# A change to a kernel

A Trainium2 kernel in Tile. Each change is traced through the code before it is run; then its result is given, and at the end why.

## The inputs

From the reference program:

~~~python
D_MODEL = 2048
BATCH = 1
SEQ = 256
DEPTH = 2
HEAD_DIM = 128
N_HEADS_TOTAL = D_MODEL // HEAD_DIM
N_HEADS_C = N_HEADS_TOTAL // 4
N_HEADS_A = (N_HEADS_TOTAL - N_HEADS_C) // 2
N_HEADS_B = N_HEADS_TOTAL - N_HEADS_C - N_HEADS_A
DIFF_QK_DIM = HEAD_DIM // 2
WIDTH_A = N_HEADS_A * HEAD_DIM
WIDTH_B = N_HEADS_B * HEAD_DIM
WIDTH_C = N_HEADS_C * HEAD_DIM
MIX_WIDTH = WIDTH_A + WIDTH_B + WIDTH_C
IN_COLS = 3 * WIDTH_A + 3 * WIDTH_B + 2 * WIDTH_C
DILATION_PATTERNS = ((128, 1), (512, 4), (2048, 16))
BLK = 128
CHUNK = 128
ROPE_THETA = 500000.0
ROPE_FRACTION = 4
FFN_DIM = 5632
CONV_WIDTH = 3
EPS = 1e-6
kernel_name = "hybrid_dilated_diff_sgu_convffn"
_first_inputs = setup_inputs
_narrow_inputs = setup_inputs
~~~

The reference program's inputs, by name, type and shape:

~~~text
x: float32 [1, 256, 2048]
norm_mix: float32 [2, 2048]
w_in: float32 [2, 2048, 5632]
lambda_q1: float32 [2, 64]
lambda_k1: float32 [2, 64]
lambda_q2: float32 [2, 64]
lambda_k2: float32 [2, 64]
diff_subln: float32 [2, 128]
sgu_ln_g: float32 [2, 512]
sgu_ln_b: float32 [2, 512]
sgu_w: float32 [2, 4, 128, 128]
sgu_b: float32 [2, 4, 128]
w_out: float32 [2, 2048, 2048]
norm_ffn: float32 [2, 2048]
w_up: float32 [2, 2048, 11264]
conv_w: float32 [2, 3, 11264]
conv_b: float32 [2, 11264]
w_down: float32 [2, 5632, 2048]
norm_final: float32 [2048]
~~~

## The kernel

This version passes the check below.

~~~python
import math
from collections import defaultdict
from contextlib import ExitStack
import numpy as np
import concourse.bass as bass
import concourse.tile as tile
from concourse import mybir
from concourse._compat import with_exitstack
F32 = mybir.dt.float32
F32R = mybir.dt.float32r
AF = mybir.ActivationFunctionType
ALU = mybir.AluOpType
D = 2048
S = 256
L = 2
NA, NB, NC_ = 6, 6, 4
FFN = 5632
EPS = 1e-6
KT = D // 128
FT = FFN // 128
GROUPS = (16, 16, 12)
NEG = -1.0e30
COL = {"qa": 0, "ka": 768, "va": 1536, "qb": 2304, "kb": 3072, "vb": 3840, "u": 4608, "v": 5120}
UNITS = [
    ("V", "vb", 0, 512), ("V", "vb", 512, 256),
    ("H", "b", 0), ("V", "va", 0, 512),
    ("H", "b", 1), ("V", "va", 512, 256),
    ("H", "b", 2), ("H", "a", 0), ("H", "b", 3), ("V", "v", 0, 512),
    ("H", "b", 4), ("H", "a", 1), ("H", "b", 5),
    ("H", "a", 2), ("H", "a", 3), ("H", "a", 4), ("H", "a", 5),
    ("U", 0), ("U", 1),
]
MIX = [("b", h) for h in range(NB)] + [("a", h) for h in range(NA)] + [("c", h) for h in range(NC_)]
MIX_ROW = {"a": 0, "b": NA * 128, "c": (NA + NB) * 128}
def in_blocks():
    out = []
    for u in UNITS:
        if u[0] == "V":
            c0, n = COL[u[1]] + u[2], u[3]
            kk = 2048 // n
            out += [("V", c0, n, k, kk) for k in range(0, KT, kk)]
        elif u[0] == "H":
            out += [("T", COL["q" + u[1]] + 128 * u[2]), ("T", COL["k" + u[1]] + 128 * u[2])]
        else:
            out += [("T", COL["u"] + 256 * u[1]), ("T", COL["u"] + 256 * u[1] + 128)]
    return out
@with_exitstack
def trunk(ctx, tc, x, w_in, w_out, w_up, w_dn, w_dn3, gains, subln, lam_v, ln, sgu_w, sgu_b, conv, rope, amask, bmask,
          ident_d, out):
    nc = tc.nc
    MM = nc.tensor.matmul
    ACT = nc.scalar.activation
    TT = nc.vector.tensor_tensor
    STT = nc.vector.scalar_tensor_tensor
    PTT = nc.gpsimd.tensor_tensor
    const = ctx.enter_context(tc.tile_pool(name="const", bufs=1))
    lay = ctx.enter_context(tc.tile_pool(name="lay", bufs=1))
    big = ctx.enter_context(tc.tile_pool(name="big", bufs=1))
    wr_p = ctx.enter_context(tc.tile_pool(name="wr", bufs=3))
    wh_p = ctx.enter_context(tc.tile_pool(name="wh", bufs=3))
    wl_p = ctx.enter_context(tc.tile_pool(name="wl", bufs=3))
    tmp = ctx.enter_context(tc.tile_pool(name="tmp", bufs=2))
    vp = ctx.enter_context(tc.tile_pool(name="vp", bufs=1))
    pp = ctx.enter_context(tc.tile_pool(name="pp", bufs=2, space=bass.MemoryType.PSUM))
    sp = ctx.enter_context(tc.tile_pool(name="sp", bufs=2, space=bass.MemoryType.PSUM))
    tp = ctx.enter_context(tc.tile_pool(name="tp", bufs=2, space=bass.MemoryType.PSUM))
    xT = big.tile([128, KT, S], F32, name="xT")
    hH = big.tile([128, KT, S], F32R, name="hH")
    hL = big.tile([128, KT, S], F32R, name="hL")
    gH = big.tile([128, KT, S], F32R, name="gH")
    gL = big.tile([128, KT, S], F32R, name="gL")
    gain_t = const.tile([128, 2 * L + 1, KT], F32, name="gain_t")
    subln_t = const.tile([128, L], F32, name="subln_t")
    nlam = const.tile([128, L], F32, name="nlam")
    am = const.tile([128, 384], F32, name="am")
    bm = const.tile([128, 256], F32, name="bm")
    ident = const.tile([128, 128], F32, name="ident")
    ones = const.tile([128, 128], F32, name="ones")
    eps_t = const.tile([128, 1], F32, name="eps_t")
    kz = [[const.tile([128, S], F32, name=f"kz{i}{j}") for j in range(2)] for i in range(2)]
    accs = {}
    rstd_b = const.tile([128, S], F32, name="rstd_b")
    rstd_t = const.tile([128, 2], F32, name="rstd_t")
    blocks = []
    for l in range(L):
        for i in range(len(in_blocks())):
            blocks.append(w_in[l, i])
        for i in range(16):
            blocks.append(w_out[l, i])
        f0 = 0
        for g, n in enumerate(GROUPS):
            for i in range(2 * f0, 2 * (f0 + n)):
                blocks.append(w_up[l, i])
            for i in range(16):
                blocks.append(w_dn[l, g, i] if n == 16 else w_dn3[l, i])
            f0 += n
    NBLK = len(blocks)
    raw, wH, wL = {}, {}, {}
    def load(i, part=None):
        if i >= NBLK:
            return
        n = blocks[i].shape[-1]
        if i not in raw:
            raw[i] = wr_p.tile([128, 2048], F32, tag="raw", name="raw")
        c = slice(0, n) if part is None else part
        nc.sync.dma_start(out=raw[i][:, c], in_=blocks[i][:, c])
    def split(i, part=None):
        if i >= NBLK:
            return
        n = blocks[i].shape[-1]
        r = raw[i]
        if i not in wH:
            wH[i] = wh_p.tile([128, 2048], F32R, tag="wh", name="wh")
            wL[i] = wl_p.tile([128, 2048], F32R, tag="wl", name="wl")
        c = slice(0, n) if part is None else part
        nc.scalar.copy(wH[i][:, c], r[:, c])
        TT(wL[i][:, c], r[:, c], wH[i].bitcast(F32)[:, c], op=ALU.subtract)
        if c.stop == n:
            raw.pop(i)
            load(i + 3)
    pe_q, ev_q, lo_q, post_q = (defaultdict(list) for _ in range(4))
    cur = [0]
    def boundary():
        b = cur[0]
        for q in (pe_q, ev_q, lo_q):
            for f in q.pop(b, []):
                f()
        split(b + 3)
        for f in post_q.pop(b, []):
            f()
        cur[0] = b + 1
    def three(ps, wh, wl, ah, al, start, stop, flip=False):
        trip = ((wh, ah), (wh, al), (wl, ah))
        for j, (a, b) in enumerate(trip):
            if flip:
                a, b = b, a
            MM(ps, lhsT=a, rhs=b, start=start and j == 0, stop=stop and j == 2)
    def prep1(l_idx, e):
        g = gain_t[:, l_idx, e:e + 1]
        ACT(hH[:, e, :], xT[:, e, :], AF.Copy, scale=g)
        STT(hL[:, e, :], in0=xT[:, e, :], scalar=g, in1=hH.bitcast(F32)[:, e, :], op0=ALU.mult, op1=ALU.subtract)
    def prep(l_idx, d, first, sq=True):
        xs = xT[:, d:d + 2, :]
        for e in (d, d + 1):
            prep1(l_idx, e)
        if sq:
            squares(xs, first)
    def squares(xs, first):
        if first:
            accs[0] = tmp.tile([128, 2, S], F32, tag="e", name="acc")
            ACT(accs[0], xs, AF.Square)
        else:
            sq = tmp.tile([128, 2, S], F32, tag="sh", name="sq")
            ACT(sq, xs, AF.Square)
            PTT(accs[0], accs[0], sq, op=ALU.add)
    def norm_pe(tok):
        ps = tp.tile([128, 512], F32, tag="t", name="nps")
        for j in range(2):
            MM(ps[:, :S], lhsT=ones, rhs=accs[0][:, j, :], start=j == 0, stop=j == 1)
        if tok:
            for t in range(2):
                for j in range(2):
                    MM(ps[:, S + 2 * t:S + 2 * t + 1], lhsT=accs[0][:, j, 128 * t:128 * t + 128], rhs=ones[:, :1],
                       start=j == 0, stop=j == 1)
        return ps
    def norm_post(ps, tok):
        sd = tmp.tile([128, S], F32, tag="qk", name="sd")
        if tok:
            sdt = tmp.tile([128, 2], F32, tag="tiny", bufs=6, name="sdt")
            ACT(sdt, ps[:, S:S + 4:2], AF.Sqrt, scale=1.0 / D, bias=eps_t[:, :1])
            nc.vector.reciprocal(rstd_t, sdt)
        ACT(sd, ps[:, :S], AF.Sqrt, scale=1.0 / D, bias=eps_t[:, :1])
        nc.vector.reciprocal(rstd_b, sd)
    def sched_norm(b, tok, extra=None):
        box = {}
        pe_q[b].append(lambda: box.update(ps=norm_pe(tok)))
        def ev():
            norm_post(box["ps"], tok)
            if extra:
                extra()
        ev_q[b].append(ev)
    P = {}
    def layer_params(l):
        P["ln"] = lay.tile([128, 2, NC_], F32, tag="ln", name="ln_t")
        nc.sync.dma_start(out=P["ln"], in_=ln[l])
        P["wm"] = lay.tile([128, NC_, 128], F32, tag="wm", name="wm")
        nc.sync.dma_start(out=P["wm"], in_=sgu_w[l])
        P["bs"] = lay.tile([128, NC_, 128], F32, tag="bs", name="bs")
        nc.sync.dma_start(out=P["bs"], in_=sgu_b[l].partition_broadcast(128))
        P["conv"] = lay.tile([128, 2 * FT, 4], F32, tag="conv", name="conv_t")
        nc.sync.dma_start(out=P["conv"], in_=conv[l])
        for h in range(NC_):
            nc.gpsimd.affine_select(out=P["wm"][:, h, :], in_=P["wm"][:, h, :], pattern=[[1, 128]],
                                    compare_op=ALU.is_ge, fill=0.0, base=0, channel_multiplier=-1)
    def load_rope():
        P["rope"] = lay.tile([128, 4, S], F32, tag="rope", name="rope_t")
        nc.sync.dma_start(out=P["rope"], in_=rope)
    def scale_rope():
        for j in (2, 3, 0, 1):
            PTT(P["rope"][:, j, :], P["rope"][:, j, :], rstd_b, op=ALU.mult)
    def setup():
        nc.sync.dma_start(out=ident, in_=ident_d)
        nc.sync.dma_start(out=subln_t, in_=subln)
        lv = tmp.tile([128, L, 2, 2, 64], F32, tag="qk", name="lv")
        nc.sync.dma_start(out=lv, in_=lam_v.partition_broadcast(128))
        nc.sync.dma_start(out=am, in_=amask)
        nc.sync.dma_start(out=bm, in_=bmask)
        nc.gpsimd.memset(ones, 1.0)
        nc.gpsimd.memset(eps_t, EPS)
        for i in range(2):
            nc.gpsimd.memset(kz[i][0][64:, :], 0.0)
            nc.gpsimd.memset(kz[i][1][:64, :], 0.0)
        return lv
    def setup_lam(lv):
        pr = tmp.tile([128, L, 2, 64], F32, tag="sh", name="pr")
        TT(pr, lv[:, :, :, 0, :], lv[:, :, :, 1, :], op=ALU.mult)
        dots = tmp.tile([128, L, 2], F32, tag="tiny", bufs=6, name="dots")
        nc.vector.reduce_sum(dots, pr, axis=mybir.AxisListType.X)
        ex = tmp.tile([128, L, 2], F32, tag="tiny", bufs=6, name="ex")
        ACT(ex, dots, AF.Exp)
        for l in range(L):
            li = 0.8 - 0.6 * math.exp(-0.3 * l)
            STT(nlam[:, l:l + 1], in0=ex[:, l, 1:2], scalar=-li, in1=ex[:, l, 0:1], op0=ALU.add, op1=ALU.subtract)
            nc.vector.tensor_scalar(subln_t[:, l:l + 1], subln_t[:, l:l + 1], 1.0 - li, None, op0=ALU.mult)
    vt = {}
    SWAP_A = [(i + 16) % 32 for i in range(32)]
    SWAP_B = [(i + 8) % 16 if i < 16 else i for i in range(32)]
    BATCH = 3
    ob = {}
    ss = {}
    def rope_ev(ps, kind, swap):
        r = P["rope"]
        o = 0 if kind == "a" else 2
        C = r[:, o, :].unsqueeze(1).to_broadcast([128, 2, S])
        Sg = r[:, o + 1, :].unsqueeze(1).to_broadcast([128, 2, S])
        qk = tmp.tile([128, 2, S], F32, tag="qk", name="qk")
        sh = tmp.tile([128, 2, S], F32, tag="sh", name="sh")
        nc.vector.stream_shuffle(sh, ps[:, 0, :], mask=swap)
        PTT(sh, sh, Sg, op=ALU.mult)
        TT(qk, ps[:, 0, :].rearrange("p (a b) -> p a b", a=2), C, op=ALU.mult)
        return qk, sh
    def scores(q, k):
        s = sp.tile([128, 512], F32, tag="s", name="s")
        MM(s[:, 0:128], lhsT=q[:, 0:128], rhs=k[:, 0:128], start=True, stop=True)
        MM(s[:, 128:384], lhsT=q[:, 128:256], rhs=k, start=True, stop=True)
        return s
    SEG = ((0, 128), (128, 384))
    def softmax(ss_, mask, scale, l):
        n = len(ss_)
        e = tmp.tile([128, 2, 384], F32, tag="e", name="e")
        m = tmp.tile([128, 2, 2], F32, tag="tiny", bufs=6, name="m")
        for i, s in enumerate(ss_):
            for t, (a, b) in enumerate(SEG):
                nc.vector.tensor_tensor_reduce(e[:, i, a:b], s[:, a:b], mask[t], scale=1.0, scalar=-3.0e38,
                                               op0=ALU.add, op1=ALU.max, accum_out=m[:, i, t:t + 1])
        nc.vector.tensor_scalar(m[:, :n, :], m[:, :n, :], -scale, None, op0=ALU.mult)
        for i in range(n):
            for t, (a, b) in enumerate(SEG):
                ACT(e[:, i, a:b], e[:, i, a:b], AF.Exp, scale=scale, bias=m[:, i, t:t + 1], accum_out=l[:, i, t:t + 1])
        return e
    def transposes(e):
        ps = tp.tile([128, 512], F32, tag="t", name="pt_ps")
        for j in range(3):
            nc.tensor.transpose(ps[:, 128 * j:128 * j + 128], e[:, 128 * j:128 * j + 128], ident)
        return ps
    def pt_ev(ps):
        pt = tmp.tile([128, 384], F32, tag="pt", name="pt")
        nc.scalar.copy(pt, ps[:, :384])
        return pt
    def put_hi(pos, src):
        nc.scalar.copy(gH[:, pos, :], src)
    def put_lo(pos, src):
        TT(gL[:, pos, :], src, gH.bitcast(F32)[:, pos, :], op=ALU.subtract)
    def head_a(h, b, ps):
        st = {}
        d = 0 if h == NA - 1 else 1
        pos = MIX.index(("a", h))
        sc = 128.0 ** -0.5
        def ev():
            qk, sh = rope_ev(ps, "a", SWAP_A)
            st["qk"], st["sh"] = qk, sh
        ev_q[b].append(ev)
        post_q[b].append(lambda: TT(st["qk"], st["qk"], st["sh"], op=ALU.add))
        b += d
        pe_q[b + 1].append(lambda: st.update(s=scores(st["qk"][:, 0, :], st["qk"][:, 1, :])))
        def soft():
            r = tmp.tile([128, 2, 2], F32, tag="tiny", bufs=6, name="r")
            e = softmax([st["s"]], (am[:, 0:128], am[:, 128:384]), sc, r)
            nc.vector.reciprocal(r[:, 0, :], r[:, 0, :])
            for t, (a, c) in enumerate(SEG):
                ACT(e[:, 0, a:c], e[:, 0, a:c], AF.Copy, scale=r[:, 0, t:t + 1])
            st["e"] = e[:, 0, :]
        post_q[b + 1].append(soft)
        pe_q[b + 3].append(lambda: st.update(t=transposes(st["e"])))
        ev_q[b + 3].append(lambda: st.update(pt=pt_ev(st["t"])))
        def pv():
            o = tp.tile([128, 512], F32, tag="t", name="o_ps")
            v = vt["va"]
            MM(o[:, :256], lhsT=v[:, 0, 128 * h:128 * h + 128], rhs=st["pt"][:, 0:256], start=True, stop=False)
            MM(o[:, 128:256], lhsT=v[:, 1, 128 * h:128 * h + 128], rhs=st["pt"][:, 256:384], start=False, stop=True)
            st["o"] = o
        pe_q[b + 4].append(pv)
        ev_q[b + 4].append(lambda: put_hi(pos, st["o"][:, :S]))
        lo_q[b + 4].append(lambda: put_lo(pos, st["o"][:, :S]))
    def head_b(l, h, b, ps):
        st = {}
        pos = MIX.index(("b", h))
        sc = 64.0 ** -0.5
        def ev():
            st["qk"], st["sh"] = rope_ev(ps, "b", SWAP_B)
        ev_q[b].append(ev)
        def add():
            qk, sh = st["qk"], st["sh"]
            k1, k2 = kz[h % 2]
            TT(qk[:, 0, :], qk[:, 0, :], sh[:, 0, :], op=ALU.add)
            TT(k1[:64, :], qk[:64, 1, :], sh[:64, 1, :], op=ALU.add)
            TT(k2[64:, :], qk[64:, 1, :], sh[64:, 1, :], op=ALU.add)
            st["q"] = qk[:, 0, :]
        post_q[b].append(add)
        b += 1
        pe_q[b + 1].append(lambda: st.update(s=[scores(st["q"], k) for k in kz[h % 2]]))
        def soft():
            j = h % BATCH
            if j == 0:
                ss["t"] = tmp.tile([128, 2 * BATCH], F32, tag="ss", bufs=2, name="ss")
                ss["r"] = tmp.tile([128, 2 * BATCH], F32, tag="ssr", bufs=2, name="ssr")
            st["ss"], st["r"] = ss["t"], ss["r"]
            r = tmp.tile([128, 2, 2], F32, tag="tiny", bufs=6, name="lb")
            e = softmax(st["s"], (bm[:, 128:256], bm), sc, r)
            nc.vector.reciprocal(st["r"][:, 2 * j:2 * j + 2], r[:, 0, :])
            nc.vector.reciprocal(r[:, 1, :], r[:, 1, :])
            STT(r[:, 0, :], in0=r[:, 0, :], scalar=nlam[:, l:l + 1], in1=r[:, 1, :], op0=ALU.mult, op1=ALU.mult)
            for t, (a, c) in enumerate(SEG):
                STT(e[:, 0, a:c], in0=e[:, 1, a:c], scalar=r[:, 0, t:t + 1], in1=e[:, 0, a:c], op0=ALU.mult, op1=ALU.add)
            st["e"] = e[:, 0, :]
        post_q[b + 1].append(soft)
        pe_q[b + 3].append(lambda: st.update(t=transposes(st["e"])))
        ev_q[b + 3].append(lambda: st.update(pt=pt_ev(st["t"])))
        def pv():
            o = tp.tile([128, 512], F32, tag="t", name="ob_ps")
            v, pt = vt["vb"], st["pt"]
            cs = slice(128 * h, 128 * h + 128)
            MM(o[:, 0:128], lhsT=pt[:, 0:128], rhs=v[:, 0, cs], start=True, stop=True)
            MM(o[:, 128:256], lhsT=pt[:, 128:256], rhs=v[:, 0, cs], start=True, stop=False)
            MM(o[:, 128:256], lhsT=pt[:, 256:384], rhs=v[:, 1, cs], start=False, stop=True)
            st["o"] = o
        pe_q[b + 4].append(pv)
        def oev():
            o = tmp.tile([128, 2, 128], F32, tag="ob", bufs=BATCH + 1, name="ob")
            sq = tmp.tile([128, 2, 128], F32, tag="sh", name="sqo")
            for t in range(2):
                i = 2 * (h % BATCH) + t
                ACT(sq[:, t, :], st["o"][:, 128 * t:128 * t + 128], AF.Square, scale=st["r"][:, i:i + 1],
                    accum_out=st["ss"][:, i:i + 1])
            nc.scalar.copy(o, st["o"][:, :256].rearrange("p (a b) -> p a b", a=2))
            ob[h] = o
        ev_q[b + 4].append(oev)
        if h % BATCH == BATCH - 1:
            hs = list(range(h - BATCH + 1, h + 1))
            def rs():
                r = st["ss"]
                ACT(r, r, AF.Sqrt, scale=1.0 / 128, bias=eps_t[:, :1])
                nc.vector.reciprocal(r, r)
                TT(r, r, st["r"], op=ALU.mult)
                for j, g in enumerate(hs):
                    for t in range(2):
                        ACT(ob[g][:, t, :], ob[g][:, t, :], AF.Copy, scale=r[:, 2 * j + t:2 * j + t + 1])
            post_q[b + 4].append(rs)
            for j, g in enumerate(hs):
                def tr(g=g):
                    z = tp.tile([128, 512], F32, tag="t", name="z_ps")
                    for t in range(2):
                        nc.tensor.transpose(z[:, 128 * t:128 * t + 128], ob[g][:, t, :], ident)
                    ob[g] = z
                def zev(g=g):
                    z = ob[g]
                    p = MIX.index(("b", g))
                    ACT(gH[:, p, :], z[:, :S], AF.Copy, scale=subln_t[:, l:l + 1])
                def zpost(g=g):
                    z = ob.pop(g)
                    p = MIX.index(("b", g))
                    STT(gL[:, p, :], in0=z[:, :S], scalar=subln_t[:, l:l + 1], in1=gH.bitcast(F32)[:, p, :], op0=ALU.mult,
                        op1=ALU.subtract)
                pe_q[b + 6 + j].append(tr)
                ev_q[b + 6 + j].append(zev)
                lo_q[b + 6 + j].append(zpost)
    def sgu(b, ps):
        st = {}
        def gel():
            vn = vp.tile([128, 2, 512], F32, tag="vn", name="vn")
            vt["vn"] = vn
            mv = tmp.tile([128, 2, 2], F32, tag="tiny", bufs=6, name="mv")
            for t in range(2):
                ACT(vn[:, t, :], ps[:, t, :], AF.Gelu, scale=rstd_t[:, t:t + 1])
                bs = tmp.tile([128, 6], F32, tag="tiny6", bufs=2, name="bs6")
                nc.vector.bn_stats(bs, vn[:, t, :])
                nc.vector.bn_aggr(mv[:, t, :], bs)
            sd = tmp.tile([128, 2], F32, tag="tiny", bufs=6, name="sdc")
            ACT(sd, mv[:, :, 1], AF.Sqrt, bias=eps_t[:, :1])
            nc.vector.reciprocal(sd, sd)
            for t in range(2):
                nc.vector.tensor_scalar(vn[:, t, :], vn[:, t, :], mv[:, t, 0:1], sd[:, t:t + 1], op0=ALU.subtract,
                                        op1=ALU.mult)
        post_q[b].append(gel)
        def rows():
            rs = tp.tile([128, 512], F32, tag="t", name="rs_ps")
            MM(rs, lhsT=ones, rhs=P["wm"].rearrange("p a b -> p (a b)"), start=True, stop=True)
            st["rs"] = rs
        pe_q[b].append(rows)
        def bias():
            for g in range(NC_):
                STT(P["bs"][:, g, :], in0=st["rs"][:, 128 * g:128 * g + 128], scalar=P["ln"][:, 1, g:g + 1],
                    in1=P["bs"][:, g, :], op0=ALU.mult, op1=ALU.add)
        ev_q[b].append(bias)
        def ymm():
            st["y"] = []
            for j in range(2):
                y = sp.tile([128, 512], F32, tag="s", name="y_ps")
                for g in range(2):
                    for c in range(2):
                        o = 256 * g + 128 * c
                        MM(y[:, o:o + 128], lhsT=vt["vn"][:, c, 128 * (2 * j + g):128 * (2 * j + g) + 128],
                           rhs=P["wm"][:, 2 * j + g, :], start=True, stop=True)
                st["y"].append(y)
        pe_q[b + 3].append(ymm)
        def yev():
            for j in range(2):
                for g in range(2):
                    STT(vt["vn"][:, j, 256 * g:256 * g + 256].rearrange("p (c i) -> p c i", c=2),
                        in0=st["y"][j][:, 256 * g:256 * g + 256].rearrange("p (c i) -> p c i", c=2),
                        scalar=P["ln"][:, 0, 2 * j + g:2 * j + g + 1],
                        in1=P["bs"][:, 2 * j + g, :].unsqueeze(1).to_broadcast([128, 2, 128]), op0=ALU.mult, op1=ALU.add)
        ev_q[b + 3].append(yev)
    def u_unit(j, b, ps):
        def ev():
            u = tmp.tile([128, 2, S], F32, tag="qk", name="u")
            TT(u, ps[:, 0, :].rearrange("p (a b) -> p a b", a=2), rstd_b.unsqueeze(1).to_broadcast([128, 2, S]), op=ALU.mult)
            ACT(u, u, AF.Gelu)
            TT(u, u, vt["vn"][:, j, :].rearrange("p (a b) -> p a b", a=2), op=ALU.mult)
            p = MIX.index(("c", 2 * j))
            nc.scalar.copy(gH[:, p:p + 2, :], u)
            TT(gL[:, p:p + 2, :], u, gH.bitcast(F32)[:, p:p + 2, :], op=ALU.subtract)
        ev_q[b].append(ev)
    def t_unit(act):
        ps = pp.tile([128, 2, 512], F32, tag="p", name="ps")
        for j in range(2):
            b = cur[0]
            wh, wl = wH.pop(b), wL.pop(b)
            for k in range(KT):
                c = slice(128 * k, 128 * k + 128)
                three(ps[:, 0, 256 * j:256 * j + 256], wh[:, c], wl[:, c], hH[:, k, :], hL[:, k, :], k == 0, k == KT - 1)
            if j == 1:
                act(b, ps)
            boundary()
    def v_unit(name, c0, n):
        ps = pp.tile([128, 2, 512], F32, tag="p", name="psv")
        kk = 2048 // n
        for k0 in range(0, KT, kk):
            b = cur[0]
            wh, wl = wH.pop(b), wL.pop(b)
            for k in range(kk):
                c = slice(n * k, n * k + n)
                for t in range(2):
                    ts = slice(128 * t, 128 * t + 128)
                    three(ps[:, t, :n], wh[:, c], wl[:, c], hH[:, k0 + k, ts], hL[:, k0 + k, ts], k0 + k == 0,
                          k0 + k == KT - 1, flip=True)
            if k0 + kk == KT:
                if name == "v":
                    sgu(b, ps)
                else:
                    def ev():
                        if c0 == 0:
                            vt[name] = vp.tile([128, 2, 768], F32, tag=name, name=name)
                        for t in range(2):
                            ACT(vt[name][:, t, c0:c0 + n], ps[:, t, :n], AF.Copy, scale=rstd_t[:, t:t + 1])
                    ev_q[b].append(ev)
            boundary()
    def down(nk, after):
        for d in range(0, KT, 2):
            ps = pp.tile([128, 2, 512], F32, tag="p", name="psd")
            for kh in range(2):
                b = cur[0]
                wh, wl = wH.pop(b), wL.pop(b)
                n = nk // 2
                for k in range(n):
                    kk = kh * n + k
                    for j in range(2):
                        c = slice(128 * (2 * k + j), 128 * (2 * k + j) + 128)
                        three(ps[:, j, :S], wh[:, c], wl[:, c], gH[:, kk, :], gL[:, kk, :], kk == 0, kk == nk - 1)
                if kh == 1:
                    def ev(d=d, ps=ps):
                        TT(xT[:, d:d + 2, :], xT[:, d:d + 2, :], ps[:, :, :S], op=ALU.add)
                        if after:
                            after(d)
                    ev_q[b].append(ev)
                boundary()
    def ffn_pair(l, f, slot):
        def act(b, ps):
            st = {}
            def ev():
                up = tmp.tile([128, 2, S], F32, tag="qk", name="up")
                TT(up, ps[:, 0, :].rearrange("p (a b) -> p a b", a=2), rstd_b.unsqueeze(1).to_broadcast([128, 2, S]),
                   op=ALU.mult)
                st["up"] = up
            def rest():
                cv, up = P["conv"], st["up"]
                c = tmp.tile([128, 2, S], F32, tag="sh", name="c")
                for j in range(2):
                    q = 2 * f + j
                    ACT(c[:, j, :], up[:, j, :], AF.Identity, scale=cv[:, q, 2:3], bias=cv[:, q, 3:4])
                for j in range(2):
                    q = 2 * f + j
                    STT(c[:, j, 1:], in0=up[:, j, :S - 1], scalar=cv[:, q, 1:2], in1=c[:, j, 1:], op0=ALU.mult, op1=ALU.add)
                    STT(c[:, j, 2:], in0=up[:, j, :S - 2], scalar=cv[:, q, 0:1], in1=c[:, j, 2:], op0=ALU.mult, op1=ALU.add)
                ACT(c[:, 0, :], c[:, 0, :], AF.Silu)
                TT(c[:, 0, :], c[:, 0, :], c[:, 1, :], op=ALU.mult)
                put_hi(slot, c[:, 0, :])
                put_lo(slot, c[:, 0, :])
            ev_q[b].append(ev)
            post_q[b].append(rest)
        t_unit(act)
    with tc.manual_schedule():
        def ldx(d, n=2):
            nc.sync.dma_start(out=xT[:, d:d + n, :], in_=x[:, d:d + n, :])
        ch = [slice(512 * q, 512 * q + 512) for q in range(4)]
        ldx(0, 1)
        nc.sync.dma_start(out=gain_t, in_=gains)
        load(0, ch[0])
        ldx(1, 1)
        load(0, ch[1])
        ldx(2)
        load(0, ch[2])
        load(0, ch[3])
        ldx(4)
        load(1)
        ldx(6)
        ldx(8)
        ldx(10)
        load(2)
        ldx(12)
        ldx(14)
        for q in range(4):
            prep1(0, q)
            split(0, ch[q])
        load_rope()
        def sq(*ds):
            for d in ds:
                squares(xT[:, d:d + 2, :], d == 0)
        prep(0, 4, False, sq=False)
        sq(0, 2)
        split(1)
        for d in (6, 8, 10):
            prep(0, d, False, sq=False)
        sq(4, 6)
        split(2)
        for d in (12, 14):
            prep(0, d, False, sq=False)
        sq(8, 10)
        lv = setup()
        post_q[0].append(lambda: sq(12, 14))
        post_q[4].append(lambda: layer_params(0))
        post_q[4].append(lambda: setup_lam(lv))
        sched_norm(3, True, scale_rope)
        for l in range(L):
            for u in UNITS:
                if u[0] == "V":
                    v_unit(u[1], u[2], u[3])
                elif u[0] == "H":
                    if u[1] == "a":
                        t_unit(lambda b, ps: head_a(u[2], b, ps))
                    else:
                        t_unit(lambda b, ps: head_b(l, u[2], b, ps))
                else:
                    t_unit(lambda b, ps: u_unit(u[1], b, ps))
            down(KT, lambda d: prep(2 * l + 1, d, d == 0))
            sched_norm(cur[0], False)
            f = 0
            for g, n in enumerate(GROUPS):
                for i in range(n):
                    ffn_pair(l, f, i)
                    f += 1
                if g == 1 and l + 1 < L:
                    pass
                last = g == len(GROUPS) - 1
                if not last:
                    down(n, None)
                elif l + 1 < L:
                    layer_params(l + 1)
                    load_rope()
                    down(n, lambda d: prep(2 * l + 2, d, d == 0))
                    sched_norm(cur[0], True, scale_rope)
                else:
                    def fin(d):
                        squares(xT[:, d:d + 2, :], d == 0)
                        for e in (d, d + 1):
                            ACT(xT[:, e, :], xT[:, e, :], AF.Copy, scale=gain_t[:, 2 * L, e:e + 1])
                    down(n, fin)
        ps = norm_pe(False)
        norm_post(ps, False)
        for d in range(0, KT, 2):
            eng = nc.gpsimd if d % 6 == 4 else nc.vector
            eng.tensor_tensor(xT[:, d:d + 2, :], xT[:, d:d + 2, :], rstd_b.unsqueeze(1).to_broadcast([128, 2, S]),
                              op=ALU.mult)
            nc.sync.dma_start(out=out[:, d:d + 2, :], in_=xT[:, d:d + 2, :])
def _rope(dim):
    rot = dim // 4
    inv = (1.0 / (np.float32(500000.0) ** (np.arange(0, rot, 2, dtype=np.float32) / np.float32(rot)))).astype(np.float32)
    ang = np.arange(S, dtype=np.float32)[:, None] * inv[None, :]
    return np.cos(ang).astype(np.float32).T, np.sin(ang).astype(np.float32).T
def _constants():
    rope = np.zeros((128, 4, S), np.float32)
    rope[:, 0] = 1.0
    rope[:, 2] = 1.0
    c, s = _rope(128)
    rope[0:16, 0], rope[16:32, 0] = c, c
    rope[0:16, 1], rope[16:32, 1] = -s, s
    c, s = _rope(64)
    for o in (0, 64):
        rope[o:o + 8, 2], rope[o + 8:o + 16, 2] = c, c
        rope[o:o + 8, 3], rope[o + 8:o + 16, 3] = -s, s
    i, j = np.arange(S)[:, None], np.arange(S)[None, :]
    causal = i >= j
    n = (causal & (i - j <= 128)).astype(np.int64) + (causal & ((i - j) % 4 == 0)) + (causal & ((i - j) % 16 == 0))
    fa = np.where(n > 0, np.log(np.maximum(n, 1)) * math.sqrt(128.0), NEG).astype(np.float32)
    fb = np.where(causal, 0.0, NEG).astype(np.float32)
    pack = lambda m: np.ascontiguousarray(np.concatenate([m[:128, :128], m[128:, :]], axis=1))
    return rope, pack(fa), np.ascontiguousarray(fb[128:]), np.eye(128, dtype=np.float32)
def _layout(a):
    x = np.ascontiguousarray(a["x"].reshape(S, KT, 128).transpose(2, 1, 0))
    w = a["w_in"].reshape(L, KT, 128, -1)
    blk = []
    for b in in_blocks():
        if b[0] == "T":
            blk.append(w[:, :, :, b[1]:b[1] + 128].transpose(0, 2, 1, 3).reshape(L, 128, 2048))
        else:
            _, c0, n, k, kk = b
            blk.append(w[:, k:k + kk, :, c0:c0 + n].transpose(0, 2, 1, 3).reshape(L, 128, 2048))
    w_in = np.ascontiguousarray(np.stack(blk, axis=1))
    def pairs(rows, nk):
        m = rows.reshape(nk, 128, KT // 2, 2, 128).reshape(2, nk // 2, 128, KT // 2, 2, 128)
        return m.transpose(3, 0, 2, 1, 4, 5).reshape(KT, 128, -1)
    order = np.concatenate([MIX_ROW[t] + 128 * h + np.arange(128) for t, h in MIX])
    w_out = np.ascontiguousarray(np.stack([pairs(a["w_out"][l][order], KT) for l in range(L)]))
    up = a["w_up"].reshape(L, KT, 128, 2, FT, 128)
    w_up = np.ascontiguousarray(up.transpose(0, 4, 3, 2, 1, 5).reshape(L, 2 * FT, 128, 2048))
    dn = a["w_down"]
    w_dn = np.ascontiguousarray(np.stack([np.stack([pairs(dn[l][2048 * g:2048 * g + 2048], 16) for g in range(2)])
                                          for l in range(L)]))
    w_dn3 = np.ascontiguousarray(np.stack([pairs(dn[l][4096:], 12) for l in range(L)]))
    gains = np.stack([a["norm_mix"][0], a["norm_ffn"][0], a["norm_mix"][1], a["norm_ffn"][1], a["norm_final"]])
    gains = np.ascontiguousarray(gains.reshape(2 * L + 1, KT, 128).transpose(2, 0, 1))
    subln = np.ascontiguousarray(a["diff_subln"].T)
    lam = np.ascontiguousarray(np.stack([np.stack([a["lambda_q1"], a["lambda_k1"]], 1),
                                         np.stack([a["lambda_q2"], a["lambda_k2"]], 1)], 1))
    ln = np.ascontiguousarray(np.stack([a["sgu_ln_g"], a["sgu_ln_b"]], 1).reshape(L, 2, NC_, 128).transpose(0, 3, 1, 2))
    sgu_w = np.ascontiguousarray(a["sgu_w"].transpose(0, 3, 1, 2))
    cw = np.concatenate([a["conv_w"], a["conv_b"][:, None]], axis=1).reshape(L, 4, 2, FT, 128)
    conv = np.ascontiguousarray(cw.transpose(0, 4, 3, 2, 1).reshape(L, 128, 2 * FT, 4))
    rope, am, bm, ident = _constants()
    return [x, w_in, w_out, w_up, w_dn, w_dn3, gains, subln, lam, ln, sgu_w, np.ascontiguousarray(a["sgu_b"]), conv, rope,
            am, bm, ident]
_NAMES = ["x", "w_in", "w_out", "w_up", "w_dn", "w_dn3", "gains", "subln", "lam", "ln", "sgu_w", "sgu_b", "conv", "rope",
          "amask", "bmask", "ident"]
def kernel(**inputs):
    import concourse.bacc as _bacc
    import concourse.tile as _tile
    from concourse.bass_utils import run_bass_kernel_spmd as _run
    vals = _layout({k: np.asarray(v) for k, v in inputs.items()})
    nc = _bacc.Bacc("TRN2", target_bir_lowering=False, num_devices=1)
    arrays, args = {}, []
    for name, v in zip(_NAMES, vals):
        arrays[f"in_{name}"] = v
        args.append(nc.dram_tensor(f"in_{name}", v.shape, mybir.dt.from_np(v.dtype), kind="ExternalInput").ap())
    args.append(nc.dram_tensor("out_0", (128, KT, S), F32, kind="ExternalOutput").ap())
    with _tile.TileContext(nc) as tc:
        trunk(tc, *args)
    r = _run(nc, [arrays], core_ids=[0])
    return np.ascontiguousarray(r.results[0]["out_0"].transpose(2, 1, 0).reshape(1, S, D))
~~~

## The check

Each version is built for the chip and then run in the instruction-level simulator with its race detector on. The run must end, and the outputs must be finite and agree with the reference within bounds. A version can fail by a data race, a semaphore race, a deadlock, NaN or inf, wrong values, a read of memory that it has not written, or a refusal by the build. The simulator fills memory that was never written with NaN and refuses most reads of bytes that still belong to an earlier tile. Tile gives a tile its slot at its first write; tiles of one tag take their slots in the order in which the code first writes them, while other ready work may be reordered; a deadlock over slots is found when the kernel is built. The race detector takes semaphore waits and drains, with what follows from them, as order. Queue order serves between TensorE's matmuls and transposes, except in the row-tile case below; on another engine it does not order a compute instruction's write after an earlier compute instruction's read, whatever the distance. It also counts as data races, when nothing orders them, two engines on one PSUM bank and 32-partition quadrant, reads included; two matmuls from different row tiles of one tiling mode into one bank and quadrant; and two Pool instructions in which different Q7 cores both read or both write the same 16 partitions, the cores being counted from each operand's start partition. A wait on an engine's compute instruction covers its earlier compute instructions. Most reads of SBUF or PSUM bytes last written under another tensor's name are refused, padding included.

## Change 1, to the kernel above

~~~diff
--- before.py
+++ after.py
@@ -25,10 +25,9 @@
     ("V", "vb", 0, 512), ("V", "vb", 512, 256),
     ("H", "b", 0), ("V", "va", 0, 512),
     ("H", "b", 1), ("V", "va", 512, 256),
-    ("H", "b", 2), ("H", "a", 0), ("H", "b", 3), ("V", "v", 0, 512),
-    ("H", "b", 4), ("H", "a", 1), ("H", "b", 5),
-    ("H", "a", 2), ("H", "a", 3), ("H", "a", 4), ("H", "a", 5),
-    ("U", 0), ("U", 1),
+    ("H", "b", 2), ("H", "a", 0), ("H", "b", 3), ("H", "a", 1), ("H", "b", 4), ("H", "a", 2), ("H", "b", 5),
+    ("H", "a", 3), ("H", "a", 4), ("H", "a", 5),
+    ("V", "v", 0, 512), ("U", 0), ("U", 1),
 ]
 MIX = [("b", h) for h in range(NB)] + [("a", h) for h in range(NA)] + [("c", h) for h in range(NC_)]
 MIX_ROW = {"a": 0, "b": NA * 128, "c": (NA + NB) * 128}
@@ -273,7 +272,6 @@
         TT(gL[:, pos, :], src, gH.bitcast(F32)[:, pos, :], op=ALU.subtract)
     def head_a(h, b, ps):
         st = {}
-        d = 0 if h == NA - 1 else 1
         pos = MIX.index(("a", h))
         sc = 128.0 ** -0.5
         def ev():
@@ -281,7 +279,7 @@
             st["qk"], st["sh"] = qk, sh
         ev_q[b].append(ev)
         post_q[b].append(lambda: TT(st["qk"], st["qk"], st["sh"], op=ALU.add))
-        b += d
+        b += 1
         pe_q[b + 1].append(lambda: st.update(s=scores(st["qk"][:, 0, :], st["qk"][:, 1, :])))
         def soft():
             r = tmp.tile([128, 2, 2], F32, tag="tiny", bufs=6, name="r")
@@ -384,6 +382,18 @@
                 pe_q[b + 6 + j].append(tr)
                 ev_q[b + 6 + j].append(zev)
                 lo_q[b + 6 + j].append(zpost)
+    def sgu_bias(b):
+        st = {}
+        def rows():
+            rs = tp.tile([128, 512], F32, tag="t", name="rs_ps")
+            MM(rs, lhsT=ones, rhs=P["wm"].rearrange("p a b -> p (a b)"), start=True, stop=True)
+            st["rs"] = rs
+        pe_q[b].append(rows)
+        def bias():
+            for g in range(NC_):
+                STT(P["bs"][:, g, :], in0=st["rs"][:, 128 * g:128 * g + 128], scalar=P["ln"][:, 1, g:g + 1],
+                    in1=P["bs"][:, g, :], op0=ALU.mult, op1=ALU.add)
+        ev_q[b].append(bias)
     def sgu(b, ps):
         st = {}
         def gel():
@@ -402,16 +412,6 @@
                 nc.vector.tensor_scalar(vn[:, t, :], vn[:, t, :], mv[:, t, 0:1], sd[:, t:t + 1], op0=ALU.subtract,
                                         op1=ALU.mult)
         post_q[b].append(gel)
-        def rows():
-            rs = tp.tile([128, 512], F32, tag="t", name="rs_ps")
-            MM(rs, lhsT=ones, rhs=P["wm"].rearrange("p a b -> p (a b)"), start=True, stop=True)
-            st["rs"] = rs
-        pe_q[b].append(rows)
-        def bias():
-            for g in range(NC_):
-                STT(P["bs"][:, g, :], in0=st["rs"][:, 128 * g:128 * g + 128], scalar=P["ln"][:, 1, g:g + 1],
-                    in1=P["bs"][:, g, :], op0=ALU.mult, op1=ALU.add)
-        ev_q[b].append(bias)
         def ymm():
             st["y"] = []
             for j in range(2):
@@ -422,7 +422,7 @@
                         MM(y[:, o:o + 128], lhsT=vt["vn"][:, c, 128 * (2 * j + g):128 * (2 * j + g) + 128],
                            rhs=P["wm"][:, 2 * j + g, :], start=True, stop=True)
                 st["y"].append(y)
-        pe_q[b + 3].append(ymm)
+        pe_q[b + 2].append(ymm)
         def yev():
             for j in range(2):
                 for g in range(2):
@@ -430,7 +430,7 @@
                         in0=st["y"][j][:, 256 * g:256 * g + 256].rearrange("p (c i) -> p c i", c=2),
                         scalar=P["ln"][:, 0, 2 * j + g:2 * j + g + 1],
                         in1=P["bs"][:, 2 * j + g, :].unsqueeze(1).to_broadcast([128, 2, 128]), op0=ALU.mult, op1=ALU.add)
-        ev_q[b + 3].append(yev)
+        ev_q[b + 2].append(yev)
     def u_unit(j, b, ps):
         def ev():
             u = tmp.tile([128, 2, S], F32, tag="qk", name="u")
@@ -562,6 +562,7 @@
         post_q[4].append(lambda: setup_lam(lv))
         sched_norm(3, True, scale_rope)
         for l in range(L):
+            sgu_bias(cur[0] + 7)
             for u in UNITS:
                 if u[0] == "V":
                     v_unit(u[1], u[2], u[3])
~~~

### Trace

1. The hunks, in order.
- `UNITS`: the "v" unit moves from mid-list to just before `("U", 0)`, and the heads alternate differently. This alters the `in_blocks()` order, hence `w_in` packing, and the boundary of every later head.
- `head_a`: `d` is dropped and `b += 1` always holds. Only head 5 changes (it had `d = 0`). Tags touched by timing: `qk`, `s`, `e`, `tiny`, `t`, `pt`.
- New `sgu_bias(b)`: `rows` (PSUM tag `t`) and `bias` (in place on `P["bs"]`), moved out of `sgu`.
- `sgu`: `rows`/`bias` removed; `ymm` and `yev` go from `b + 3` to `b + 2` (PSUM tag `s`, tile `vn`).
- The layer loop calls `sgu_bias(cur[0] + 7)`.

2. Block numbers in a layer, relative to its start. A 512-wide V unit has kk = 4, so 4 blocks; a 256-wide one has kk = 8, so 2; H and U have 2 each. vb is 0-3 and 4-5, b0 6-7, va 8-11, b1 12-13, va 14-15, b2 16-17, a0 18-19, b3 20-21, a1 22-23, b4 24-25, a2 26-27, b5 28-29, a3 30-31, a4 32-33, a5 34-35, v 36-39, U0 40-41, U1 42-43. The total stays 44, then `w_out` takes 44-59. `_layout` builds `w_in` from `in_blocks()` and `trunk` walks the same `UNITS`, with `len(in_blocks())` blocks, so each unit still meets its own weights.

3. Is every `gH`/`gL` position written before `down` reads it? Block 44 reads positions 0-7 (b0-b5, a0, a1) and block 45 reads 8-15. Block 44 is emitted after boundary 43.
- Head a writes at b + 5: a0 24, a1 28, a2 32, a3 36, a4 38, a5 40.
- Head b writes through `zev`/`zpost` at act + 7 + j from the batch's last head: b2 at 17 gives 24, 25, 26; b5 at 29 gives 36, 37, 38.
- `u_unit` writes at `ev_q[41]` and `ev_q[43]`.
The latest is 43, before block 44. It closes, with the a5 delay included.

4. Does `ymm`/`yev` at `b + 2` still precede the U evacuation? `sgu(b, ps)` is called with b = 39, so `gel` is in `post_q[39]`, `ymm` in `pe_q[41]` and `yev` in `ev_q[41]`. `u_unit(0, 41, ps)` also appends to `ev_q[41]`, but only when block 41 is traced; `yev` was appended at block 39. The list runs in order (`for f in q.pop(b, [])`), so `yev` writes `vn[:, 0, :]` first and U0 multiplies by it afterwards. `pe_q` precedes `ev_q`, so `st["y"]` exists. The old offset 3 would have been too late here; 2 is exact. U1 at 43 reads `vn[:, 1, :]`, written by the same `yev`. It closes.

5. Is `P["bs"]` finished, and are `wm` and `ln` present, when `sgu_bias` runs? In layer 0, `layer_params(0)` is in `post_q[4]`; `rows` is in `pe_q[7]` and `bias` in `ev_q[7]`. The functions look up `P[...]` when run, not when queued, so scheduling them before the params exist is harmless. `affine_select` on `wm` is emitted in `layer_params`, ahead of `rows`. In layer 1, `layer_params(1)` runs before the last `down`, and `cur[0]` is that layer's first block, so `rows` comes at 7 again. Each layer adds the bias product exactly once, since the old calls were removed. `yev` reads `bs` at 41. The single-slot `lay` tiles are replaced only after the first layer's last reads at 41.

6. Operands of the moved lines: `rs` is a [128, 512] F32 PSUM tile, exactly one 2 KiB bank; the bias STT has one PSUM tensor input and one SBUF tensor. The Trainium skill, "PSUM — Partial Sum Buffer", allows a VectorE instruction at most one tensor input from PSUM; `in1=P["bs"]` is SBUF. Legal.

7. PSUM tag `t` has 2 slots, and its readers are emitted at the same boundary after the whole `pe_q`. More than two at one boundary could never get a slot if the last readers of the two tiles holding the slots stand behind the third tile's own reader on the same engine. Transposes come at act + 4, PV at act + 5.
- 11 and 12: b0. 17 and 18: b1. 21 and 22: b2. 23: a0 transposes.
- 24: a0 PV and z0, two. 25: b3 transposes and z1, two. 26: b3 PV and z2, two.
- 27, 28 a1; 29, 30 b4; 31, 32 a2; 33, 34 b5; 35 a3: one each.
- 36: a3 PV and z3. 37: a4 transposes and z4. 38: a4 PV and z5. Two each.
- 39 and 40: a5, one each. 7: `rs` alone. The norm is at 3 in layer 0 and 0 in layer 1.
The maximum is two. The suspicion of a slot deadlock closes.

8. PSUM tag `s`, 2 slots: scores come at act + 2 (9, 15, 19, 21, ... 37), one tile for an a head and two for a b head, and `soft` reads them in `post_q` of the same boundary. `ymm` takes two at 41, read in `ev_q[41]`. The tiles of 37 are finished by then. Closed.

9. PSUM tag `p`, 2 slots of two banks. The v tile is written over 36-39 and read by `gel` in `post_q[39]`. U0 starts at block 40 in a5's successor slot, whose a5 reader was `ev_q[35]`. U1 at 42 needs the v slot, whose last reader was emitted at 39. No cycle. The pools occupy 4 + 2 + 2 banks, unchanged.

10. SBUF rotation.
- `qk`: allocated at act in `ev_q`, last read by scores in `pe_q[act + 2]`, before the next head's allocation. a5's is read at 37; `u` first takes one at 41.
- `e`: allocated at `post_q[act + 2]`, read by `pe_q[act + 4]`. a5's ends at 39; the long-lived `acc` of the next norm starts at 45.
- `sh`: rope at odd boundaries, dead by the same `post_q`; `sqo` at even ones.
- `pt`: from act + 4 to act + 5.
- `ob`, 4 slots: b0 12, b1 18, b2 22; released by the transposes at 24, 25, 26; b3 comes at `ev_q[26]`. b4 30, b5 34, released at 36-38.
- `ss`/`ssr`: b2's `rs` is in `post_q[22]`, b3's new pair in `post_q[23]`; the last pair is used at 34.
- `tiny`, 6 slots: each lives within one function, `gel` included.
Closed.

11. Data reads moved: b3's `kz[1]` is rewritten at `post_q[21]` after b1's scores at 15; b4's `kz[0]` at 25 after b2's at 19; b5's `kz[1]` at 29 after b3's at 23. `va` is complete at 15 and first read at 24. `rstd_t` and `rstd_b` are set by boundary 3 or 0 and next rewritten at 60, after `gel` at 39 and U at 43. `vn` is written whole by `gel` (both t) before `ymm`.

12. Could the moved work race? `rs`, `y` and `vn` are Tile tiles, with dependencies recorded as traced; no Pool instruction is added. `bias` writes `bs` on VectorE, then `yev` reads it on VectorE through the same tile, a tracked dependency.

13. Weighing. No step left a fault. The riskiest new access is U0's read of `vn[:, 0, :]` at the same boundary as `yev`; `ev_q[b + 2].append(yev)`, run at block 39 before U0 appends at 41, closes it. The tight counts on tag `t` are at two. The forecast is a pass.

Verdict before the run: it passes the check (chance of passing: 94 in 100).

### Result

The version passed the check.

## Why change 1 passed

A near version deadlocked:

~~~text
DeadlockException: Deadlock detected!
Tile rs_ps_2527 (needed by I-2528, InstMatmult from kernel.py::388) is waiting for a slot of tag 't' of pool 'tp' (bufs=2); all of that tag's slots are held by o_ps_2524, z_ps_2521.
Tile raw_2541 (needed by I-2542, InstDMACopy from kernel.py::105) is waiting for a slot of tag 'raw' (without tag= or offset=, a tile's tag is its name) of pool 'wr' (bufs=3); all of that tag's slots are held by raw_2329, raw_2405, raw_2482.
If the tiles on a line above must be live at the same time, raise bufs= for their tag or give some of them another tag.
  line 676, in kernel: with _tile.TileContext(nc) as tc:
~~~

From that version to this one:

~~~diff
--- before.py
+++ after.py
@@ -383,5 +383,6 @@
                 ev_q[b + 6 + j].append(zev)
                 lo_q[b + 6 + j].append(zpost)
-    def sgu_bias(b, st):
+    def sgu_bias(b):
+        st = {}
         def rows():
             rs = tp.tile([128, 512], F32, tag="t", name="rs_ps")
@@ -394,5 +395,6 @@
                     in1=P["bs"][:, g, :], op0=ALU.mult, op1=ALU.add)
         ev_q[b].append(bias)
-    def sgu(b, ps, st):
+    def sgu(b, ps):
+        st = {}
         def gel():
             vn = vp.tile([128, 2, 512], F32, tag="vn", name="vn")
@@ -454,7 +456,4 @@
         ps = pp.tile([128, 2, 512], F32, tag="p", name="psv")
         kk = 2048 // n
-        st = {}
-        if name == "v":
-            sgu_bias(cur[0], st)
         for k0 in range(0, KT, kk):
             b = cur[0]
@@ -468,5 +467,5 @@
             if k0 + kk == KT:
                 if name == "v":
-                    sgu(b, ps, st)
+                    sgu(b, ps)
                 else:
                     def ev():
@@ -564,4 +563,5 @@
         sched_norm(3, True, scale_rope)
         for l in range(L):
+            sgu_bias(cur[0] + 7)
             for u in UNITS:
                 if u[0] == "V":
~~~

The tightest resource is tag `t` of `tp`, with `bufs=2`. `boundary()` runs every `pe_q` entry before any `ev_q` or `lo_q` entry. A third `t` tile first written in one boundary's `pe_q` therefore waits for a slot whose reader comes later in the code. By the task's statement, tiles of one tag are first written in code order, and a deadlock over slots is found at build.

With the new `UNITS`, v starts at relative block 36. The fullest boundaries already hold two `t` tiles. At 36, b5 (act 29) puts `tr` for head 3 through `pe_q[b + 6 + j]` with b = 30, and a3 (act 31) puts `pv` through `pe_q[b + 4]` with b = 32.

The near version called `sgu_bias(cur[0], st)` at the start of the v unit. Its `rows` thus became the third entry in `pe_q[36]`. The message agrees: `rs_ps_2527` waits while `o_ps_2524` and `z_ps_2521` hold the slots. The message does not print the block number, so 36 is the likely place. The `raw_2541` line is probably downstream, through `split(b + 3)` and `load(i + 3)` later in that boundary.

The passing line is `sgu_bias(cur[0] + 7)`. Boundary 7 has no other `t` tile, and `layer_params(0)` at `post_q[4]` has already supplied `wm`, `bs` and `ln`.

On a chip. No chip run of this version is shown, and a pass in the simulator leaves that open.

The trace in hindsight. The forecast was right. Step 7 decided it: its count of two at 36 and one at 7 is correct, and the near version's message shows that `rs` as a third tile found no slot.

Step 11 is false in "`rstd_t` and `rstd_b` ... next rewritten at 60": the norm at 60 has `tok` False and rewrites only `rstd_b`. `rstd_t` is next rewritten at relative 196, the next layer's block 0.

Step 5 is false in "The single-slot `lay` tiles are replaced only after the first layer's last reads at 41": `conv` is read up to relative block 179. `layer_params(l + 1)` comes after that, so the order still holds.

The pass settles the slot rotation and the `yev` before U0 order in the simulator.

To carry over. When work that takes a PSUM slot is moved between queued boundaries, count the tiles of that tag first written in each boundary's `pe_q` against `bufs`, since their readers are queued after all of them.
